# A change to a kernel

A Trainium2 kernel in Tile. Each change is traced through the code before it is run; then its result is given, and at the end why.

## The inputs

From the reference program:

~~~python
D_MODEL = 1024
BATCH = 1
SEQ = 1024
DEPTH = 1
DEC_BATCH = 8
DEC_SEQ = 4
PAST_LEN = 8192
PAGE_SIZE = 128
MIX_WIDTH = D_MODEL
HGRN_WIDTH = MIX_WIDTH // 2
RET_WIDTH = MIX_WIDTH - HGRN_WIDTH
HGRN_HEADS = 4
HGRN_HEAD_DIM = HGRN_WIDTH // HGRN_HEADS
RET_HEADS = 4
RET_HEAD_DIM = RET_WIDTH // RET_HEADS
IN_SIZES = [HGRN_WIDTH] * 4 + [RET_WIDTH] * 4
IN_COLS = sum(IN_SIZES)
D_FF = ((8 * D_MODEL // 3 + 255) // 256) * 256
CHUNK = 64
ROPE_BASE = 10000.0
DEEPNORM_ALPHA = (2.0 * DEPTH) ** 0.25
DEEPNORM_BETA = (8.0 * DEPTH) ** -0.25
EPS = 1e-5
kernel_name = "hymba_hgrn2_retnet_deepnorm_step"
F32 = jnp.float32
_first_inputs = setup_inputs
_narrow_inputs = setup_inputs
~~~

The reference program's inputs, by name, type and shape:

~~~text
x_prompt: float32 [1, 1024, 1024]
x_sample: float32 [8, 4, 1024]
state_hgrn: float32 [1, 8, 4, 128, 128]
state_ret: float32 [1, 8, 4, 128, 128]
w_in: float32 [1, 1024, 4096]
lb_logits: float32 [2, 512]
hgrn_norm_g: float32 [1, 4, 128]
ret_norm_g: float32 [1, 4, 128]
w_out: float32 [1, 1024, 1024]
ln1_g: float32 [1, 1024]
ln1_b: float32 [1, 1024]
w_gate: float32 [1, 1024, 2816]
w_up: float32 [1, 1024, 2816]
w_down: float32 [1, 2816, 1024]
ln2_g: float32 [1, 1024]
ln2_b: float32 [1, 1024]
~~~

## The kernel

This version passes the check below.

~~~python
from collections import deque
from contextlib import ExitStack
import numpy as np
import concourse.bass as bass
import concourse.tile as tile
from concourse import mybir
F32 = mybir.dt.float32
F32R = mybir.dt.float32r
I32 = mybir.dt.int32
U8 = mybir.dt.uint8
AF = mybir.ActivationFunctionType
ALU = mybir.AluOpType
P = 128
D = 1024
KT = D // P
NP = 1024
NS = 8
TS = 4
ND = NS * TS
T = NP + ND
C = 128
NCH = NP // C
H = 4
FF = 2816
NF = FF // P
CW = 352
NC3 = T // CW
PAST = 8192
RR = 1.1
RA = 1.3
RB = 1.5
RO = 1.4
RF = 2.0
CHB = [(0, 400), (400, 400), (800, 256)]
CBM = 400
W2 = (6, 5)
PC = 7
XG = (1, 3)
XS = 5
W1 = ((1, 2), (1, 2), (1, 2))
QB = 2
TP = 2
PM = (2, 5)
PS = 3
ALPHA = 2.0 ** 0.25
EPS = 1e-5
MAGIC = float(0x5F3759DF)
LEVELS = [1, 2, 4, 8, 16, 32, 64]
SMALL = LEVELS[:5]
B32 = 32
GAM = [1.0 - 2.0 ** (-5 - h) for h in range(H)]
_CI = {}
def _consts():
    parts = []
    off = 0
    def put(name, a):
        nonlocal off
        a = np.asarray(a, np.float64).reshape(P, -1)
        _CI[name] = (off, a.shape[1])
        off += a.shape[1]
        parts.append(a)
    put("ident", np.eye(P))
    put("eye", np.tile(np.eye(B32), (P // B32, 1)))
    put("mean", np.full((P, P), 1.0 / D))
    j = np.arange(P)[:, None]
    i = np.arange(P)[None, :]
    put("dm", np.stack([(i >= j) * g ** (-(j + 1.0)) for g in GAM], 1))
    put("ku", np.stack([g ** (127.0 - np.arange(P)) for g in GAM], 1))
    c = np.ones((P, 2 * H, 9))
    for h, g in enumerate(GAM):
        c[:, H + h, :8] = (g ** (np.arange(P) + 1.0))[:, None]
    put("oc", c)
    put("oc2", c * c / P)
    t = np.arange(ND)
    put("crs", np.broadcast_to(np.stack([g ** (t % TS + 1.0) for g in GAM])[None], (P, H, ND)))
    js, is_ = t[:, None], t[None, :]
    dms = np.zeros((P, H, ND))
    for h, g in enumerate(GAM):
        dms[:ND, h] = ((js // TS == is_ // TS) & (is_ >= js)) * g ** np.maximum(is_ - js, 0.0)
    put("dms", dms)
    us = np.ones((P, H))
    for h, g in enumerate(GAM):
        us[:ND, h] = g ** (TS - 1.0 - t % TS)
    put("us", us)
    ms = np.zeros((P, NS))
    for p in range(96):
        ms[p, (p % ND) // TS] = 1.0
    put("ms", ms)
    put("mq", np.broadcast_to((np.arange(NS)[:, None] == t[None, :] // TS)[None], (P, NS, ND)))
    put("one", np.ones((P, 1)))
    cst = np.concatenate(parts, 1).astype(np.float32)
    masks = np.zeros((P, len(SMALL), 16), np.float32)
    for l, m in enumerate(SMALL):
        idx = [x for x in range(B32) if x & m]
        for q, x in enumerate(idx):
            for y in range(P):
                z = y % B32
                if not (z & m) and z // (2 * m) == x // (2 * m):
                    masks[y, l, q] = 1
    pos = np.concatenate([np.arange(NP), PAST + np.arange(ND) % TS]).astype(np.float32)
    half = P // 2
    inv = np.power(10000.0, (-np.arange(half, dtype=np.float32) / np.float32(half)).astype(np.float64)).astype(np.float32)
    ang = (pos[None, :] * inv[:, None]).astype(np.float32).astype(np.float64)
    cs = np.stack([np.concatenate([np.cos(ang)] * 2, 0), np.concatenate([-np.sin(ang), np.sin(ang)], 0)], 1)
    return cst, masks.reshape(P, -1), cs.astype(np.float32)
_CST, _MASKS, _CS = _consts()
def body(tc, ctx, a):
    nc = tc.nc
    V, S, G, PE = nc.vector, nc.scalar, nc.gpsimd, nc.tensor
    mul, add, sub = ALU.mult, ALU.add, ALU.subtract
    AX = mybir.AxisListType.X
    const = ctx.enter_context(tc.tile_pool(name="const", bufs=1))
    big = ctx.enter_context(tc.tile_pool(name="big", bufs=1))
    tmp = ctx.enter_context(tc.tile_pool(name="tmp", bufs=1))
    wp = ctx.enter_context(tc.tile_pool(name="wp", bufs=1))
    psb = {}
    def pj():
        return psb["p"].tile([P, 512], F32, tag="pj", name="pj", bufs=psb["pj"])
    def mx():
        return psb["p"].tile([P, 512], F32, tag="mx", name="mx", bufs=8 - psb["pj"])
    X = big.tile([P, 2, KT, T], F32R, name="X")
    cst = const.tile([P, a["cst"].shape[1]], F32, name="cst")
    masks = const.tile([P, len(SMALL), 16], U8, name="masks")
    par = const.tile([P, 2 * H + 4 * KT], F32, name="par")
    lbt = const.tile([P, 2, H], F32, name="lbt")
    wbar = const.tile([P, KT], F32, name="wbar")
    def K_(name):
        o, n = _CI[name]
        return cst[:, o:o + n]
    ident = K_("ident")
    gh = par[:, 0:2 * H]
    l1g, l1b, l2g, l2b = [par[:, 2 * H + i * KT:2 * H + (i + 1) * KT] for i in range(4)]
    side = deque()
    done = set()
    credit = [0.0]
    def step():
        while side:
            try:
                next(side[0][1])
                return True
            except StopIteration:
                done.add(side.popleft()[0])
        return False
    def drain(key):
        while key not in done and any(k == key for k, _ in side):
            step()
    def tick(rate):
        credit[0] += rate
        while credit[0] >= 1.0:
            credit[0] -= 1.0
            if not step():
                credit[0] = 0.0
    def split(hi, lo, src, eng=None):
        S.copy(hi, src)
        (eng or V).tensor_tensor(lo, src, hi.bitcast(F32), op=sub)
    def load_w(src, shape=(P, KT, P), ext=None, eng=None, cen=None):
        raw = wp.tile(list(shape), F32, tag="wr", name="wr", bufs=2)
        nc.sync.dma_start(raw, src)
        pool, t = (ext, "x") if ext is not None else (wp, "w")
        hi = pool.tile(list(shape), F32R, tag=t + "h", name=t + "h", bufs=3)
        lo = pool.tile(list(shape), F32R, tag=t + "l", name=t + "l", bufs=3)
        if cen is True:
            mn = tmp.tile([P, 1], F32, tag="mn", name="mn", bufs=2)
            V.tensor_reduce(mn, raw, axis=AX, op=add)
            V.tensor_scalar(mn, mn, -1.0 / shape[1], None, op0=mul)
            V.tensor_scalar(raw, raw, mn, None, op0=add)
        elif cen is not None:
            V.tensor_tensor(raw, raw, cen.unsqueeze(2).to_broadcast(list(shape)), op=sub)
        split(hi, lo, raw, eng or G)
        return hi, lo
    def newton(dst, var, n):
        y = tmp.tile([P, n], F32, tag="ny", name="ny", bufs=2)
        t = tmp.tile([P, n], F32, tag="nt", name="nt", bufs=2)
        V.tensor_scalar(y.bitcast(I32), var.bitcast(I32), 1, None, op0=ALU.logical_shift_right)
        V.tensor_scalar(y.bitcast(I32), y.bitcast(I32), -1.0, MAGIC, op0=mul, op1=add)
        for it in range(3):
            V.tensor_tensor(t, y, y, op=mul)
            V.scalar_tensor_tensor(t, t, -0.5, var, op0=mul, op1=mul)
            V.scalar_tensor_tensor(dst if it == 2 else y, t, 1.5, y, op0=add, op1=mul)
    def group(out, ls, rs, rate):
        n = len(ls) * 3
        i = 0
        for (lh, ll), (rh, rl) in zip(ls, rs):
            for l, r in ((lh, rh), (lh, rl), (ll, rh)):
                PE.matmul(out, l, r, start=(i == 0), stop=(i == n - 1))
                i += 1
            if i == n // 2:
                tick(rate)
        tick(rate)
    def wk(w):
        return [(w[0][:, k], w[1][:, k]) for k in range(KT)]
    def xk(c0, n):
        return [(X[:, 0, k, c0:c0 + n], X[:, 1, k, c0:c0 + n]) for k in range(KT)]
    with ExitStack() as ctxA:
        psb["p"] = ctxA.enter_context(tc.tile_pool(name="psa", bufs=1, space=bass.MemoryType.PSUM))
        psb["pj"] = 3
        pa = ctxA.enter_context(tc.tile_pool(name="pa", bufs=1))
        def slot(tag, bufs, shape=(P, T), dt=F32):
            return pa.tile(list(shape), dt, tag=tag, name=tag, bufs=bufs)
        q0, k0 = slot("q", 2), slot("k", 2)
        cs = [slot("f", 2) for _ in range(2)]
        xr = [slot(f"M{k}", 1) for k in range(KT)]
        w0 = wp.tile([P, KT, P], F32, tag="wr", name="wr", bufs=2)
        w0h = wp.tile([P, KT, P], F32R, tag="wh", name="wh", bufs=3)
        w0l = wp.tile([P, KT, P], F32R, tag="wl", name="wl", bufs=3)
        for i in range(2):
            ks = slice(4 * i, 4 * i + 4)
            nc.sync.dma_start(w0[:, ks], a["w_in"][4 * H][:, ks])
            split(w0h[:, ks], w0l[:, ks], w0[:, ks])
            for k in range(4 * i, 4 * i + 4):
                nc.sync.dma_start(xr[k][:, 0:CW], a["xT"][k, :, 0:CW])
                split(X[:, 0, k, 0:CW], X[:, 1, k, 0:CW], xr[k][:, 0:CW])
        pre = {4 * H: (w0h, w0l), 5 * H: load_w(a["w_in"][5 * H], eng=V)}
        for c in range(1, NC3):
            sl = slice(c * CW, (c + 1) * CW)
            for k in range(KT):
                nc.sync.dma_start(xr[k][:, sl], a["xT"][k, :, sl])
                split(X[:, 0, k, sl], X[:, 1, k, sl], xr[k][:, sl])
            cl = slice(0, CW) if c == 1 else slice(CW, T)
            for i in range(2):
                nc.sync.dma_start(cs[i][:, cl], a["cs"][:, i, cl])
        nc.sync.dma_start(cst, a["cst"])
        nc.sync.dma_start(par, a["par"])
        lraw = pa.tile([P, 2, H], F32, name="lraw")
        nc.sync.dma_start(lraw, a["lb"])
        mraw = pa.tile([P, len(SMALL) * 16], F32, name="mraw")
        nc.sync.dma_start(mraw, a["masks"])
        V.tensor_copy(masks.rearrange("p l n -> p (l n)"), mraw)
        mxl = pa.tile([P, H], F32, name="mxl")
        V.tensor_tensor(mxl, lraw[:, 0], lraw[:, 1], op=ALU.max)
        V.tensor_tensor(lraw, lraw, mxl.unsqueeze(1).to_broadcast([P, 2, H]), op=sub)
        S.activation(lraw, lraw, AF.Exp)
        V.tensor_tensor(mxl, lraw[:, 0], lraw[:, 1], op=add)
        V.reciprocal(mxl, mxl)
        V.tensor_tensor(lbt[:, 0], lraw[:, 0], mxl, op=mul)
        V.tensor_scalar(lbt[:, 1], lbt[:, 0], -1.0, 1.0, op0=mul, op1=add)
        rate = [RR]
        def proj(mt):
            w = pre.pop(mt) if mt in pre else load_w(a["w_in"][mt])
            for c in range(NC3):
                out = pj()[:, :CW]
                group(out, wk(w), xk(c * CW, CW), rate[0])
                yield slice(c * CW, (c + 1) * CW), out
        def sigt():
            return pa.tile([P, CW], F32, tag="sg", name="sg", bufs=3)
        vt = {}
        def proj_v(g, pair):
            ws = [load_w(a["w_v"][g * 2 + pair, kh], (P, 4, 256), eng=V if g and not pair else None) for kh in range(2)]
            v0, v1 = slot("v", 3, (P, NCH, P)), slot("v", 3, (P, NCH, P))
            vs = pa.tile([ND, 256], F32, tag="vs", name="vs", bufs=1)
            vst = pa.tile([96, 256], F32R, tag="vst", name="vst", bufs=1)
            wv = [(ws[k // 4][0][:, k % 4], ws[k // 4][1][:, k % 4]) for k in range(KT)]
            for w in range(NCH + 1):
                if w % 2 == 0:
                    bank = pj()
                out = bank[:, (w % 2) * 256:(w % 2) * 256 + 256]
                group(out, xk(w * C if w < NCH else T - C, C), wv, rate[0] * 0.72)
                if w % 2 == 1:
                    b4 = bank.rearrange("p (w h d) -> p w h d", w=2, h=2)
                    for hh, v in enumerate((v0, v1)):
                        S.copy(v[:, w - 1:w + 1], b4[:, :, hh])
            S.copy(vs, bank[P - ND:P, :256])
            S.copy(vst[0:ND], vs)
            S.copy(vst[2 * ND:3 * ND], vs)
            V.tensor_tensor(vst[ND:2 * ND], vs, vst[0:ND].bitcast(F32), op=sub)
            for hh, v in enumerate((v0, v1)):
                vt[g, 2 * pair + hh] = (v, vs[:, hh * P:(hh + 1) * P], vst[:, hh * P:(hh + 1) * P])
        qf = {}
        def proj_hqf(h):
            q, k, f = slot("q", 2), slot("k", 2), slot("f", 2)
            for sl, out in proj(h):
                sg = sigt()
                S.activation(sg, out, AF.Sigmoid)
                V.tensor_tensor(q[:, sl], out, sg, op=mul)
            for sl, out in proj(H + h):
                sg = sigt()
                S.activation(sg, out, AF.Sigmoid)
                V.tensor_scalar(f[:, sl], sg, lbt[:, 1, h:h + 1], lbt[:, 0, h:h + 1], op0=mul, op1=add)
                sg = sigt()
                S.activation(sg, out, AF.Sigmoid, scale=-1.0)
                V.tensor_scalar(k[:, sl], sg, lbt[:, 1, h:h + 1], None, op0=mul)
            qf[0, h] = (q, k, f)
        def proj_rqk(h):
            q, k = (q0, k0) if h == 0 else (slot("q", 2), slot("k", 2))
            gens = [(proj(4 * H + h), q, 1.0), (proj(5 * H + h), k, P ** -0.5)]
            for gen, dst, sc in gens * NC3 if h == 0 else [x for x in gens for _ in range(NC3)]:
                sl, out = next(gen)
                sw = sigt()
                S.activation(sw[0:64], out[64:128], AF.Copy, scale=sc)
                S.activation(sw[64:128], out[0:64], AF.Copy, scale=sc)
                t1 = pa.tile([P, CW], F32, tag="t1", name="t1", bufs=2)
                V.scalar_tensor_tensor(t1, out, sc, cs[0][:, sl], op0=mul, op1=mul)
                G.tensor_tensor(sw, sw, cs[1][:, sl], op=mul)
                V.tensor_tensor(dst[:, sl], t1, sw, op=add)
            qf[1, h] = (q, k, None)
        M = {}
        def gate(g, h):
            drain((g, h))
            m = M[g, h]
            for sl, out in proj((3 if g == 0 else 7) * H + h):
                sg = sigt()
                S.activation(sg, out, AF.Sigmoid)
                V.tensor_tensor(sg, out, sg, op=mul)
                V.tensor_tensor(m[:, sl], m[:, sl], sg, op=mul)
        hat = []
        def hgrn_scores(q, k, f, ats):
            if not hat:
                hat.append(slot("at", 1, (P, NCH, C)))
                G.memset(hat[0], 0.0)
            at = hat[0]
            ain = slot("ain", 1, (P, NCH, B32))
            eye = K_("eye")
            for l, m in enumerate([0] + LEVELS):
                for hf in range(2):
                    c4 = range(4 * hf, 4 * hf + 4)
                    h4 = slice(4 * hf, 4 * hf + 4)
                    smp = hf == 1 and m < TS
                    a_ps = mx()
                    if m <= 16:
                        w = 16 if m else B32
                        def cols(t, o):
                            r = t[:, o:o + B32]
                            return r.rearrange("p (b t m) -> p b t m", t=2, m=m)[:, :, 1] if m else r
                        def into(p0, o):
                            r = a_ps[p0:p0 + B32, o:o + w]
                            return r.rearrange("p (b m) -> p b m", m=m) if m else r
                        for c in c4:
                            for b in range(4):
                                o = c * C + b * B32
                                PE.matmul(into(B32 * b, (c % 4) * w), k[:, o:o + B32], cols(q, o), start=True, stop=True)
                        if smp:
                            PE.matmul(into(0, 4 * w), k[:, NP:T], cols(q, NP), start=True, stop=True)
                    elif m == 32:
                        for c in c4:
                            for b in (0, 2):
                                o = c * C + b * B32
                                PE.matmul(a_ps[B32 * b:B32 * b + B32, (c % 4) * B32:(c % 4 + 1) * B32],
                                          k[:, o:o + B32], q[:, o + B32:o + 2 * B32], start=True, stop=True)
                    else:
                        for c in c4:
                            o = c * C
                            PE.matmul(a_ps[0:64, (c % 4) * 64:(c % 4 + 1) * 64], k[:, o:o + 64], q[:, o + 64:o + C], start=True, stop=True)
                    c0, c1 = hf * (NP // 2), (T if smp else (hf + 1) * (NP // 2))
                    if m == 0:
                        V.tensor_tensor(q[:, c0:c1], q[:, c0:c1], f[:, c0:c1], op=mul)
                        V.tensor_tensor(ain[:, h4], a_ps[:, 0:4 * B32].rearrange("p (c i) -> p c i", c=4),
                                        eye.unsqueeze(1).to_broadcast([P, 4, B32]), op=mul)
                        if smp:
                            V.tensor_tensor(ats, a_ps[:ND, 4 * B32:5 * B32], eye[:ND], op=mul)
                        yield
                        continue
                    qv, kv, fv = [t[:, c0:c1].rearrange("p (b t m) -> p b t m", t=2, m=m) for t in (q, k, f)]
                    n2 = (c1 - c0) // (2 * m)
                    V.tensor_tensor(qv[:, :, 1], qv[:, :, 1], fv[:, :, 0, 0:1].to_broadcast([P, n2, m]), op=mul)
                    V.tensor_tensor(kv[:, :, 0], kv[:, :, 0], fv[:, :, 1, 0:1].to_broadcast([P, n2, m]), op=mul)
                    V.tensor_tensor(fv[:, :, 0, 0], fv[:, :, 0, 0], fv[:, :, 1, 0], op=mul)
                    if m <= 16:
                        mk = masks[:, l - 1].rearrange("p (b m) -> p b m", m=m)
                        V.copy_predicated(
                            ain[:, h4].rearrange("p c (b t m) -> p c b t m", t=2, m=m)[:, :, :, 1],
                            mk.unsqueeze(1).to_broadcast([P, 4, 16 // m, m]),
                            a_ps[:, 0:64].rearrange("p (c b m) -> p c b m", c=4, m=m))
                        if smp:
                            V.copy_predicated(ats.rearrange("p (b t m) -> p b t m", t=2, m=m)[:, :, 1], mk[:ND],
                                              a_ps[:ND, 64:80].rearrange("p (b m) -> p b m", m=m))
                    elif m == 32:
                        for b in (0, 2):
                            r = slice(B32 * b, B32 * b + B32)
                            S.copy(at[r, h4, B32 * (b + 1):B32 * (b + 2)], a_ps[r, 0:4 * B32].rearrange("p (c i) -> p c i", c=4))
                    else:
                        S.copy(at[0:64, h4, 64:C], a_ps[0:64, 0:256].rearrange("p (c i) -> p c i", c=4))
                    yield
            for b in range(4):
                r = slice(B32 * b, B32 * b + B32)
                (S.copy if b % 2 else V.tensor_copy)(at[r, :, r], ain[r])
            return at
        def ret_scores(h, q, k, ats, qs):
            at = slot("at", 1, (P, NCH, C))
            dm = K_("dm").rearrange("p (h i) -> p h i", h=H)[:, h]
            for b in range(2):
                a_ps = mx()
                for c in range(4):
                    cc = slice((4 * b + c) * C, (4 * b + c + 1) * C)
                    PE.matmul(a_ps[:, c * C:(c + 1) * C], k[:, cc], q[:, cc], start=True, stop=True)
                V.tensor_tensor(at[:, 4 * b:4 * b + 4], a_ps.rearrange("p (c i) -> p c i", c=4),
                                dm.unsqueeze(1).to_broadcast([P, 4, C]), op=mul)
                yield
            s_ps = mx()
            PE.matmul(s_ps[:ND, :ND], k[:, NP:T], q[:, NP:T], start=True, stop=True)
            V.tensor_tensor(ats, s_ps[:ND, :ND], K_("dms").rearrange("p (h i) -> p h i", h=H)[:ND, h], op=mul)
            G.tensor_tensor(qs, q[:, NP:T], K_("crs").rearrange("p (h i) -> p h i", h=H)[:, h], op=mul)
            return at
        def mixer(g, h):
            q, k, f = qf.pop((g, h))
            gi = g * H + h
            ss = slot("ss", 1, (P, NS, P))
            nc.sync.dma_start(ss, a["st"][g][0, :, h].rearrange("s d e -> d s e"))
            ats = pa.tile([ND, ND], F32, tag="ats", name="ats", bufs=1)
            vb = []
            if g == 0:
                at = yield from hgrn_scores(q, k, f, ats)
                qs = q[:, NP:T]
            else:
                qs = pa.tile([P, ND], F32, tag="qs", name="qs", bufs=1)
                at = yield from ret_scores(h, q, k, ats, qs)
            v, vs, vst = vt.pop((g, h))
            for b in range(2):
                vb.append(pa.tile([96, 4, P], F32R, tag="vb", name="vb", bufs=2))
                G.tensor_tensor(vb[b], vst.bitcast(F32).unsqueeze(1).to_broadcast([96, 4, P]),
                                K_("ms")[:96, 4 * b:4 * b + 4].unsqueeze(2).to_broadcast([96, 4, P]), op=mul)
            qm = pa.tile([P, NS, ND], F32, tag="qm", name="qm", bufs=1)
            G.tensor_tensor(qm, qs.unsqueeze(1).to_broadcast([P, NS, ND]), K_("mq").rearrange("p (s i) -> p s i", s=NS), op=mul)
            tk = slot("tk", 1, (P, NCH, P))
            for b in range(2):
                t_ps = mx()
                for c in range(4):
                    PE.transpose(t_ps[:, c * C:(c + 1) * C], k[:, (4 * b + c) * C:(4 * b + c + 1) * C], ident)
                S.activation(tk[:, 4 * b:4 * b + 4], t_ps.rearrange("p (c d) -> p c d", c=4), AF.Copy,
                             scale=1.0 if g == 0 else K_("ku")[:, h:h + 1])
                yield
            s_ps = mx()
            PE.transpose(s_ps[:ND, :P], k[:, NP:T], ident)
            ks = pa.tile([ND, P], F32, tag="ks", name="ks", bufs=1)
            kst = pa.tile([96, P], F32R, tag="kst", name="kst", bufs=1)
            S.activation(ks, s_ps[:ND, :P], AF.Copy, scale=1.0 if g == 0 else K_("us")[:ND, h:h + 1])
            S.copy(kst[0:ND], ks)
            S.copy(kst[ND:2 * ND], ks)
            V.tensor_tensor(kst[2 * ND:3 * ND], ks, kst[0:ND].bitcast(F32), op=sub)
            st = slot("S", 1, (P, NCH, P))
            for b in range(2):
                d_ps = mx()
                for c in range(4):
                    PE.matmul(d_ps[:, c * P:(c + 1) * P], tk[:, 4 * b + c], v[:, 4 * b + c], start=True, stop=True)
                for c in range(4):
                    cc = 4 * b + c
                    if cc == 0:
                        V.tensor_copy(st[:, 0], d_ps[:, 0:P])
                    else:
                        dec = f[:, cc * C:cc * C + 1] if g == 0 else float(GAM[h] ** C)
                        V.scalar_tensor_tensor(st[:, cc], st[:, cc - 1], dec, d_ps[:, c * P:(c + 1) * P], op0=mul, op1=add)
                yield
            nc.sync.dma_start(a["so"][g][0, 0, h], st[:, NCH - 1])
            os_ps = mx()
            PE.matmul(os_ps[:ND, :P], ats, vs, start=True, stop=False)
            for s in range(NS):
                PE.matmul(os_ps[:ND, :P], qm[:, s], ss[:, s], start=False, stop=(s == NS - 1))
            ot = slot("tk", 1, (P, NCH, P))
            ots = pa.tile([ND, P], F32, tag="ots", name="ots", bufs=1)
            sq = pa.tile([P, NCH + 1], F32, tag="sq", name="sq", bufs=2)
            V.memset(sq[:, NCH:NCH + 1], 0.0)
            S.activation(ots, os_ps[:ND, :P], AF.Square)
            V.tensor_reduce(sq[:ND, NCH:NCH + 1], ots, axis=AX, op=add)
            yield
            o_ps = []
            for b in range(2):
                o = mx()
                o_ps.append(o)
                for c in range(4):
                    cc = 4 * b + c
                    PE.matmul(o[:, c * P:(c + 1) * P], at[:, cc], v[:, cc], start=True, stop=(cc == 0))
                    if cc:
                        PE.matmul(o[:, c * P:(c + 1) * P], q[:, cc * C:(cc + 1) * C], st[:, cc - 1], start=False, stop=True)
                S.activation(ot[:, 4 * b:4 * b + 4], o.rearrange("p (c d) -> p c d", c=4), AF.Square)
                V.tensor_reduce(sq[:, 4 * b:4 * b + 4], ot[:, 4 * b:4 * b + 4], axis=AX, op=add)
                yield
            V.tensor_tensor(sq, sq, K_("oc2").rearrange("p (h c) -> p h c", c=9)[:, gi], op=mul)
            V.tensor_scalar(sq, sq, EPS, None, op0=add)
            rs = pa.tile([P, NCH + 1], F32, tag="rs", name="rs", bufs=2)
            newton(rs, sq, NCH + 1)
            if g == 1:
                V.tensor_tensor(rs, rs, K_("oc").rearrange("p (h c) -> p h c", c=9)[:, gi], op=mul)
            for b in range(2):
                V.tensor_tensor(ot[:, 4 * b:4 * b + 4], o_ps[b].rearrange("p (c d) -> p c d", c=4),
                                rs[:, 4 * b:4 * b + 4].unsqueeze(2).to_broadcast([P, 4, P]), op=mul)
            V.tensor_scalar(ots, os_ps[:ND, :P], rs[:ND, NCH:NCH + 1], None, op0=mul)
            for b in range(2):
                d_ps = mx()
                PE.matmul(d_ps, kst, vb[b].rearrange("p s e -> p (s e)"), start=True, stop=True)
                if g == 0:
                    for s in range(4):
                        s4 = 4 * b + s
                        V.scalar_tensor_tensor(ss[:, s4], ss[:, s4], f[:, NP + TS * s4:NP + TS * s4 + 1],
                                               d_ps[:, s * P:(s + 1) * P], op0=mul, op1=add)
                else:
                    V.scalar_tensor_tensor(ss[:, 4 * b:4 * b + 4], ss[:, 4 * b:4 * b + 4], float(GAM[h] ** TS),
                                           d_ps.rearrange("p (s e) -> p s e", s=4), op0=mul, op1=add)
                yield
            nc.sync.dma_start(a["sso"][g][0, :, h].rearrange("s d e -> d s e"), ss)
            yield
            m = slot(f"M{gi}", 1)
            M[g, h] = m
            gsc = gh[:, gi:gi + 1]
            for b in range(2):
                t_ps = mx()
                for c in range(4):
                    PE.transpose(t_ps[:, c * C:(c + 1) * C], ot[:, 4 * b + c], ident)
                S.activation(m[:, 4 * b * C:(4 * b + 4) * C], t_ps, AF.Copy, scale=gsc)
                yield
            t_ps = mx()
            PE.transpose(t_ps[:, :ND], ots, ident[:ND, :ND])
            S.activation(m[:, NP:T], t_ps[:, :ND], AF.Copy, scale=gsc)
        def mix(g, h):
            rate[0] = RR if g else RA
            side.append(((g, h), mixer(g, h)))
        proj_rqk(0)
        proj_v(1, 0)
        mix(1, 0)
        proj_rqk(1)
        mix(1, 1)
        proj_rqk(2)
        proj_v(1, 1)
        mix(1, 2)
        proj_rqk(3)
        mix(1, 3)
        proj_hqf(0)
        proj_v(0, 0)
        mix(0, 0)
        proj_hqf(1)
        mix(0, 1)
        gate(1, 0)
        proj_hqf(2)
        proj_v(0, 1)
        mix(0, 2)
        gate(1, 1)
        proj_hqf(3)
        mix(0, 3)
        gate(1, 2)
        gate(1, 3)
        gate(0, 0)
        for k in range(KT):
            wrow = wp.tile([P, KT, P], F32, tag="wr", name="wr", bufs=2)
            nc.sync.dma_start(wrow.rearrange("p k n -> p (k n)"), a["w_or"][k])
            V.tensor_reduce(wbar[:, k:k + 1], wrow.rearrange("p k n -> p (k n)"), axis=AX, op=add)
        V.tensor_scalar(wbar, wbar, 1.0 / D, None, op0=mul)
        gate(0, 1)
        gate(0, 2)
        gate(0, 3)
        for c in range(NC3):
            sl = slice(c * CW, (c + 1) * CW)
            for gi in range(2 * H):
                split(X[:, 0, gi, sl], X[:, 1, gi, sl], M[gi // H, gi % H][:, sl])
    with ExitStack() as ctxB:
        psb["p"] = ctxB.enter_context(tc.tile_pool(name="psb", bufs=1, space=bass.MemoryType.PSUM, reuse_waits="tile"))
        psb["pj"] = 3
        pb = ctxB.enter_context(tc.tile_pool(name="pb", bufs=1, reuse_waits="tile"))
        Y = pb.tile([P, KT, T], F32, name="Y")
        def tt(tag, n, bufs=2):
            return pb.tile([P, CBM], F32, tag=tag, name=tag, bufs=bufs)[:, :n]
        def windows(n):
            return list(range(0, n - P, P)) + [n - P]
        def spread(rs, n):
            rb = mx()[:, :n]
            for j, o in enumerate(windows(n)):
                PE.matmul(rb[:, P * j:min(P * j + P, n)], rs[:, j:j + 1].to_broadcast([P, P]), ident[:, P * j - o:P], start=True, stop=True)
            return rb
        def rstd(parts, n):
            offs = windows(n)
            nw = len(offs)
            vp = mx()
            for j, o in enumerate(offs):
                for i, s2 in enumerate(parts):
                    PE.matmul(vp[:, j:j + 1], s2[:, o:o + P], K_("one"), start=(i == 0), stop=(i == len(parts) - 1))
            var = tmp.tile([P, 4], F32, tag="var", name="var", bufs=2)
            V.tensor_scalar(var[:, :nw], vp[:, :nw], 1.0 / D, EPS, op0=mul, op1=add)
            rs = tmp.tile([P, 4], F32, tag="rs3", name="rs3", bufs=2)
            newton(rs[:, :nw], var[:, :nw], nw)
            return rs
        def norm(c, g, b, final, w1=1, w2=2):
            c0, n = CHB[c]
            sl = slice(c0, c0 + n)
            yield
            s2, sb = tt("s2", n), tt("s2", n)
            for m in range(KT):
                y = Y[:, m, sl]
                acc, eng = (sb, G) if m < PS else (s2, V)
                if m in (0, PS):
                    S.activation(acc, y, AF.Square)
                else:
                    q2 = tt("q2", n)
                    S.activation(q2, y, AF.Square)
                    eng.tensor_tensor(acc, acc, q2, op=add)
                if m % 2:
                    yield
            if PS:
                V.tensor_tensor(s2, s2, sb, op=add)
            for _ in range(w1):
                yield
            rs = rstd([s2], n)
            for _ in range(w2):
                yield
            rb = spread(rs, n)
            rbs = tt("mus", n, bufs=1)
            with tc.high_priority(offset=500):
                S.copy(rbs, rb)
            for m in range(KT):
                y = Y[:, m, sl]
                if m in PM:
                    G.tensor_tensor(y, y, rbs, op=mul)
                else:
                    V.tensor_tensor(y, y, rb, op=mul)
                S.activation(y, y, AF.Identity, bias=b[:, m:m + 1], scale=g[:, m:m + 1])
                if final:
                    nc.sync.dma_start(a["yT"][m, :, sl], y)
                else:
                    split(X[:, 0, m, sl], X[:, 1, m, sl], y, G if m % 2 else V)
                if m % 2 and m < KT - 1:
                    yield
        def mean(zs, n):
            mu = mx()[:, :n]
            PE.matmul(mu, K_("mean"), zs, start=True, stop=True)
            mc = tt("mc", n, bufs=1)
            S.copy(mc, mu)
            return mc
        def center(c):
            c0, n = CHB[c]
            sl = slice(c0, c0 + n)
            zs = tt("zs", n)
            for m in range(1, KT):
                G.tensor_tensor(zs, Y[:, 0, sl] if m == 1 else zs, Y[:, m, sl], op=add)
                yield
            mc = mean(zs, n)
            yield
            for m in range(KT):
                G.tensor_tensor(Y[:, m, sl], Y[:, m, sl], mc, op=sub)
                yield
        def norm_tail(c, parts, g, b):
            c0, n = CHB[c]
            sl = slice(c0, c0 + n)
            rb = spread(rstd(parts, n), n)
            for m in range(KT):
                y = Y[:, m, sl]
                V.tensor_tensor(y, y, rb, op=mul)
                if m % 2:
                    S.activation(y, y, AF.Identity, bias=b[:, m:m + 1], scale=g[:, m:m + 1])
                else:
                    V.tensor_scalar(y, y, g[:, m:m + 1], b[:, m:m + 1], op0=mul, op1=add)
                nc.sync.dma_start(a["yT"][m, :, sl], y)
        wo = {}
        def xload(c, m, zs):
            sl = slice(CHB[c][0], sum(CHB[c]))
            nc.sync.dma_start(Y[:, m, sl], a["xT"][m, :, sl])
            if m:
                G.tensor_tensor(zs, Y[:, 0, sl] if m == 1 else zs, Y[:, m, sl], op=add)
        def xsub(c, zs, after=()):
            n = CHB[c][1]
            sl = slice(CHB[c][0], sum(CHB[c]))
            mc = mean(zs, n)
            for m in range(KT):
                y = Y[:, m, sl]
                if m in after:
                    V.scalar_tensor_tensor(y, mc, -ALPHA, y, op0=mul, op1=add)
                else:
                    (G if m in XG else V).tensor_tensor(y, y, mc, op=sub)
        zx = [tt("zs", n) for _, n in CHB[:2]]
        for m in range(KT):
            xload(0, m, zx[0])
        def oproj(c, ms):
            c0, n = CHB[c]
            sl = slice(c0, c0 + n)
            if c == 1:
                zx.append(tt("zs", CHB[2][1]))
            for i, m in enumerate(ms):
                if m not in wo:
                    wo[m] = load_w(a["w_out"][m], ext=pb if m % 2 else None, cen=wbar)
                    wo.pop(m - 6 if c % 2 == 0 else m + 6, None)
                if c < NC3 - 1:
                    xload(c + 1, i, zx[c + 1])
                out = pj()[:, :n]
                group(out, wk(wo[m]), xk(c0, n), RO)
                V.scalar_tensor_tensor(Y[:, m, sl], Y[:, m, sl], ALPHA, out, op0=mul, op1=add)
                if c == 0 and i == XS:
                    xsub(0, zx[0], ms[:i + 1])
            if c < NC3 - 1:
                xsub(c + 1, zx[c + 1])
            side.append((("n1", c), norm(c, l1g, l1b, False, *W1[c])))
        for c in range(NC3):
            oproj(c, list(range(KT))[::1 - 2 * (c % 2)])
        def gu(i, wg, wu, c, hs, mid=None, eng=None):
            po = []
            for w in (wg, wu):
                out = mx()[:, :CHB[c][1]]
                group(out, wk(w), xk(*CHB[c]), RF)
                po.append(out)
                if mid and w is wg:
                    mid()
            sg = tt("sg2", CHB[c][1])
            hh, hl = hs[c]
            with tc.high_priority(offset=500):
                S.activation(sg, po[0], AF.Silu)
                V.tensor_tensor(sg, sg, po[1], op=mul)
                split(hh[:, i], hl[:, i], sg, eng)
        def down(c, wd, hs, first, squares=None, tail=False):
            sl = slice(CHB[c][0], sum(CHB[c]))
            outs = {}
            def half(m, i):
                if i == 0:
                    outs[m] = (pj() if m < 3 or not tail else mx())[:, :CHB[c][1]]
                ms = slice(m * P, (m + 1) * P)
                n = 0
                for w, h in ((0, 0), (0, 1), (1, 0)):
                    PE.matmul(outs[m], wd[i][w][:, ms], hs[c][h][:, i], start=(i == 0 and n == 0), stop=(i == 1 and n == 2))
                    n += 1
            for m in range(5 if tail else 0):
                half(m, 0)
            for m in range(KT):
                if m not in outs:
                    half(m, 0)
                half(m, 1)
                y = Y[:, m, sl]
                with tc.high_priority(offset=500):
                    if first:
                        V.scalar_tensor_tensor(y, y, ALPHA, outs[m], op0=mul, op1=add)
                    else:
                        V.tensor_tensor(y, y, outs[m], op=add)
                    if squares is not None:
                        squares(m, y)
                tick(RF / 2)
        NPAIR = NF // 2
        pend = None
        for p in range(NPAIR):
            ts = (2 * p, 2 * p + 1)
            hs = [None] * NC3
            def halloc(c):
                hs[c] = tuple(pb.tile([P, 2, CBM], F32R, tag=n, name=n, bufs=4)[:, :, :CHB[c][1]] for n in ("hh", "hl"))
            if p == 0:
                ws = [(load_w(a["w_gate"][t], ext=e), load_w(a["w_up"][t], ext=e)) for t, e in zip(ts, (None, pb))]
                for c in range(NC3):
                    halloc(c)
                    drain(("n1", c))
                    for i, (wg, wu) in enumerate(ws):
                        gu(i, wg, wu, c, hs)
            elif p < NPAIR - 1:
                for i, t in enumerate(ts):
                    wg, wu = load_w(a["w_gate"][t]), load_w(a["w_up"][t])
                    for c in range(NC3):
                        if i == 0:
                            halloc(c)
                        gu(i, wg, wu, c, hs)
                        if pend:
                            for cc in range(NC3):
                                down(cc, *pend)
                            if p == PC + 1:
                                for cc in range(NC3):
                                    side.append((("c", cc), center(cc)))
                            pend = None
            else:
                ws = [(load_w(a["w_gate"][t], ext=e), load_w(a["w_up"][t], ext=e)) for t, e in zip(ts, (None, pb))]
                wd = [load_w(a["w_down"][t], (P, D), ext=e, cen=True) for t, e in zip(ts, (None, pb))]
                def fin(c):
                    if c < NC3 - 1:
                        down(c, wd, hs, False)
                        side.append((("n2", c), norm(c, l2g, l2b, True, *(W2 if c else (1, 2)))))
                        return
                    n = CHB[c][1]
                    s2, parts = tt("s2", n), []
                    def squares(m, y):
                        q2 = s2 if m == 0 else tt("q2", n, bufs=QB)
                        S.activation(q2, y, AF.Square)
                        if 0 < m < KT - TP:
                            V.tensor_tensor(s2, s2, q2, op=add)
                        else:
                            parts.append(q2)
                    down(c, wd, hs, False, squares, True)
                    while step():
                        pass
                    norm_tail(c, parts, l2g, l2b)
                for c in range(NC3):
                    halloc(c)
                    for i, (wg, wu) in enumerate(ws):
                        def mid(c=c):
                            if c:
                                fin(c - 1)
                        gu(i, wg, wu, c, hs, mid if i == 0 else None, G if c + i < NC3 else None)
                        if pend and i == 0:
                            for cc in range(NC3):
                                down(cc, *pend)
                            pend = None
                fin(NC3 - 1)
                break
            wd = [load_w(a["w_down"][t], (P, D), ext=pb, cen=p > PC or None) for t in ts]
            pend = (wd, hs, p == 0)
_OUT = {
    "yT": (KT, P, T),
    "hp": (1, 1, H, P, P),
    "rp": (1, 1, H, P, P),
    "hs": (1, NS, H, P, P),
    "rs": (1, NS, H, P, P),
}
def _layout(inputs):
    f = lambda n: np.asarray(inputs[n])
    c = np.ascontiguousarray
    x = np.concatenate([f("x_prompt").reshape(NP, D), f("x_sample").reshape(ND, D)], 0)
    w_in = f("w_in")[0]
    w4 = w_in.reshape(KT, P, 8, 512)
    wv = np.stack([w4[:, :, 2], w4[:, :, 6]], 0).reshape(2, 2, 4, P, 2, 256)
    col = lambda n: f(n).reshape(-1, P).T
    ins = {
        "xT": c(x.T).reshape(KT, P, T),
        "w_in": c(w_in.reshape(KT, P, 32, P).transpose(2, 1, 0, 3)),
        "w_v": c(wv.transpose(0, 4, 1, 3, 2, 5)).reshape(4, 2, P, 4, 256),
        "w_out": c(f("w_out")[0].reshape(KT, P, KT, P).transpose(2, 1, 0, 3)),
        "w_or": c(f("w_out")[0].reshape(KT, P, D)),
        "w_gate": c(f("w_gate")[0].reshape(KT, P, NF, P).transpose(2, 1, 0, 3)),
        "w_up": c(f("w_up")[0].reshape(KT, P, NF, P).transpose(2, 1, 0, 3)),
        "w_down": c(f("w_down")[0].reshape(NF, P, D)),
        "lb": c(f("lb_logits").reshape(2, H, P).transpose(2, 0, 1)),
        "par": c(np.concatenate([col("hgrn_norm_g"), col("ret_norm_g"), col("ln1_g"), col("ln1_b"), col("ln2_g"), col("ln2_b")], 1)),
        "sh": c(f("state_hgrn")),
        "sr": c(f("state_ret")),
        "cst": _CST,
        "masks": _MASKS,
        "cs": _CS,
    }
    return ins
def _program(ins):
    import concourse.bacc as _bacc
    nc = _bacc.Bacc("TRN2", target_bir_lowering=False, num_devices=1)
    a = {n: nc.dram_tensor(f"in_{n}", v.shape, mybir.dt.from_np(v.dtype), kind="ExternalInput").ap() for n, v in ins.items()}
    for n, s in _OUT.items():
        a["o_" + n] = nc.dram_tensor(f"out_{n}", s, F32, kind="ExternalOutput").ap()
    a["st"] = [a["sh"], a["sr"]]
    a["so"] = [a["o_hp"], a["o_rp"]]
    a["sso"] = [a["o_hs"], a["o_rs"]]
    a["yT"] = a["o_yT"]
    with tile.TileContext(nc, schedule_with_timeline_sim=True) as tc, ExitStack() as ctx:
        body(tc, ctx, a)
    return nc
def kernel(**inputs):
    from concourse.bass_utils import run_bass_kernel_spmd as _run
    ins = _layout(inputs)
    nc = _program(ins)
    r = _run(nc, [{f"in_{n}": v for n, v in ins.items()}], core_ids=[0]).results[0]
    y = r["out_yT"].reshape(D, T).T
    yp = np.ascontiguousarray(y[:NP]).reshape(1, NP, D)
    ys = np.ascontiguousarray(y[NP:]).reshape(NS, TS, D)
    return yp, ys, r["out_hp"], r["out_rp"], r["out_hs"], r["out_rs"]
~~~

## The check

Each version is built for the chip and then run in the instruction-level simulator with its race detector on. The run must end, and the outputs must be finite and agree with the reference within bounds. A version can fail by a data race, a semaphore race, a deadlock, NaN or inf, wrong values, a read of memory that it has not written, or a refusal by the build. The simulator fills memory that was never written with NaN and refuses most reads of bytes that still belong to an earlier tile. Tile gives a tile its slot at its first write; tiles of one tag take their slots in the order in which the code first writes them, while other ready work may be reordered; a deadlock over slots is found when the kernel is built.

## Change 1, to the kernel above

~~~diff
--- before.py
+++ after.py
@@ -35,6 +35,10 @@
 CBM = 400
 W2 = (6, 5)
 PC = 7
+LP1 = 0
+LP2 = 0
+MID = True
+HP = 500
 XG = (1, 3)
 XS = 5
 W1 = ((1, 2), (1, 2), (1, 2))
@@ -585,12 +589,14 @@
                 V.tensor_tensor(s2, s2, sb, op=add)
             for _ in range(w1):
                 yield
-            rs = rstd([s2], n)
+            with tc.high_priority(offset=LP1):
+                rs = rstd([s2], n)
             for _ in range(w2):
                 yield
-            rb = spread(rs, n)
+            with tc.high_priority(offset=LP2):
+                rb = spread(rs, n)
             rbs = tt("mus", n, bufs=1)
-            with tc.high_priority(offset=500):
+            with tc.high_priority(offset=HP):
                 S.copy(rbs, rb)
             for m in range(KT):
                 y = Y[:, m, sl]
@@ -685,7 +691,7 @@
                     mid()
             sg = tt("sg2", CHB[c][1])
             hh, hl = hs[c]
-            with tc.high_priority(offset=500):
+            with tc.high_priority(offset=HP):
                 S.activation(sg, po[0], AF.Silu)
                 V.tensor_tensor(sg, sg, po[1], op=mul)
                 split(hh[:, i], hl[:, i], sg, eng)
@@ -707,7 +713,7 @@
                     half(m, 0)
                 half(m, 1)
                 y = Y[:, m, sl]
-                with tc.high_priority(offset=500):
+                with tc.high_priority(offset=HP):
                     if first:
                         V.scalar_tensor_tensor(y, y, ALPHA, outs[m], op0=mul, op1=add)
                     else:
@@ -744,6 +750,7 @@
                                     side.append((("c", cc), center(cc)))
                             pend = None
             else:
+                ctxB.enter_context(tc.manual_schedule(engines={mybir.EngineType.PE,mybir.EngineType.DVE,mybir.EngineType.Activation,mybir.EngineType.Pool}))
                 ws = [(load_w(a["w_gate"][t], ext=e), load_w(a["w_up"][t], ext=e)) for t, e in zip(ts, (None, pb))]
                 wd = [load_w(a["w_down"][t], (P, D), ext=e, cen=True) for t, e in zip(ts, (None, pb))]
                 def fin(c):
@@ -768,13 +775,15 @@
                     halloc(c)
                     for i, (wg, wu) in enumerate(ws):
                         def mid(c=c):
-                            if c:
+                            if c and MID:
                                 fin(c - 1)
                         gu(i, wg, wu, c, hs, mid if i == 0 else None, G if c + i < NC3 else None)
                         if pend and i == 0:
                             for cc in range(NC3):
                                 down(cc, *pend)
                             pend = None
+                    if not MID and c < NC3 - 1:
+                        fin(c)
                 fin(NC3 - 1)
                 break
             wd = [load_w(a["w_down"][t], (P, D), ext=pb, cen=p > PC or None) for t in ts]
~~~

### Trace

1. Hunks in order.
 - Constants: `LP1 = 0`, `LP2 = 0`, `MID = True`, `HP = 500`.
 - `norm`: `rstd` and `spread` are wrapped in `tc.high_priority(offset=0)`. The `rbs` copy takes offset `HP`, which is 500. PSUM tag `mx` and `tmp` tags `var`, `rs3`, `ny`, `nt` are involved, with no shape change.
 - `gu` and `down`: 500 becomes `HP`, the same number.
 - Last pair (`else:` branch): `ctxB.enter_context(tc.manual_schedule(engines={PE, DVE, Activation, Pool}))` stands before the `load_w` calls. It covers everything traced afterwards until `ctxB` closes, tags `wr`, `wh`, `wl`, `xh`, `xl`, `pj`, `mx`, `sg2`, `hh`, `hl`, `s2`, `q2` among it.
 - `mid` gains `and MID`, and `if not MID and c < NC3 - 1: fin(c)` is added.

2. Constants and offsets. `HP` equals the old literal. An offset of 0 asks for no stated shift, and priorities touch no operand. `rs` and `rb` are assigned inside `with` blocks, and Python keeps them bound afterwards, so `spread(rs, n)` and `S.copy(rbs, rb)` read what they read before. No fault.

3. `MID`. With True, `if c and MID` is `if c`, and the added `if not MID` never runs. `fin(0)` runs in `mid` at c=1, `fin(1)` at c=2, and `fin(2)` after the loop. Identical traced code.

4. `manual_schedule`. Its implementation is not printed. From its name and its engine set, these four engines are emitted in the written order instead of by the priority heap. SP, which issues the DMAs, is not in the set. Does the written order of the last pair work without reordering? The slots have to be walked.

5. Tag `xh`/`xl` in pool `pb`, `bufs=3`. For p = 1..9, `wd = [load_w(a["w_down"][t], (P, D), ext=pb, ...) for t in ts]` takes two `x` tiles per pair, while gate and up use the `w` tag. NPAIR = 22 // 2 = 11, so the last pair is p = 10. On entry, `pend` holds the p = 9 `wd`: call its tiles A and B (t = 18, 19). The p = 8 pair was consumed by `down(cc, *pend)` inside p = 9, so exactly one `x` slot is free or about to be.

6. Loads at p = 10, in written order:
 - wg20: `e=None`, tag `w`.
 - wu20: tag `w`.
 - wg21: `e=pb`, tag `x`, takes the third slot.
 - wu21: tag `x`, needs A's slot.
 - wd20: tag `w`, third `w` slot.
 - wd21: tag `x`, needs B's slot.
 The `w` tag: p = 9 used wg18, wu18, wg19, wu19. Their matmuls are all written before p = 10, so those slots free without help from later code.

7. When is A released? Its readers are the matmuls `PE.matmul(outs[m], wd[i][w][:, ms], hs[c][h][:, i], ...)` in `down(cc, *pend)`. At p = 10 that call comes after `gu(i, wg, wu, c, hs, ...)` for c=0, i=0, under `if pend and i == 0:`. So A's last read is written after wu21's first write, `S.copy(hi, src)`. Does this alone close a cycle? Not yet: PE is a separate stream, and could reach those matmuls while Activation waits.

8. PE by hand. `gu` at c=0, i=0 needs wg20 and wu20, whose hi copies precede wu21's on Activation and whose lo parts precede it on Pool. Its outputs are two `mx` tiles of 8 − 3 = 5. PE gets through it. Then `down(0, *pend)` takes `pj()` for each m (`tail=False`), and `pj` has 3 buffers. m = 0, 1, 2 fill them. m = 3 needs m = 0's bank, released by the DVE instruction `V.tensor_tensor(y, y, outs[m], op=add)`. A is read for all m = 0..7 and all three chunks, 24 outputs, so DVE has to serve at least 21 of them before A's last read can issue.

9. DVE by hand in written order. Before the first of those adds stand:
 - `V.tensor_reduce(mn, raw, ...)` and two `tensor_scalar` for wd20, then for wd21 (`cen=True`).
 - In `gu`, `V.tensor_tensor(sg, sg, po[1], op=mul)`, which reads `sg` written by the Activation `AF.Silu`.
 The Silu is written after wu21's `S.copy(hi, src)`. Activation is kept in written order, so the Silu cannot run while that copy waits for A's slot. DVE's multiply therefore waits, and DVE is kept in written order too, so the `down` adds behind it wait.

10. A second closing of the same loop: `wr` has `bufs=2`. The raws go wg20, wu20, wg21, wu21, wd20, wd21. wd21's raw reuses wu21's buffer, which is free only after wu21's `S.copy` and the Pool subtraction. The `tensor_reduce` on wd21's raw precedes the `down` adds on DVE and waits for that as well. Having the DMA engine outside the set does not help, because the slot itself is not released.

11. Cycle: wu21's hi copy (Activation) → A's release → all pending `down` matmuls (PE) → `pj` banks → `down` adds (DVE) → `gu` multiply (DVE order) → Silu (Activation order) → wu21's hi copy. Could `tc.high_priority(offset=HP)` break it? It lifted Silu, multiply and adds ahead of the loads in the free scheduler. An engine kept in written order cannot use that lift. The earlier version got through because Silu and adds were ready work that could pass the blocked weight copy.

12. Could wu21 avoid A's slot? `xh` has three slots, with wg21, A and B live. `hh`/`hl` are other tags. No fourth slot exists.

13. Remaining region. `fin`, `norm` and `norm_tail` come later and are not reached. No operand or dtype changes, so no new legality or space question arises. Races are not a concern at this point, since Tile still draws the dependencies.

14. Weighing. The knobs are inert. The one active change is written order on four engines, and that order puts a slot-waiting copy ahead of the work that frees the slot, on every timing. The build is expected to find the cycle. The remaining doubt is that `manual_schedule`'s exact meaning is not printed. Forecast: deadlock over the `xh` slot in the last pair.

Verdict before the run: it deadlocks (chance of passing: 10 in 100).

### Result

The version deadlocked.

~~~text
DeadlockException: Deadlock detected!
Tile wr_12548 (needed by I-12549, InstDMACopy from kernel.py::162) is waiting for a slot of tag 'wr' (without tag= or offset=, a tile's tag is its name) of pool 'wp' (bufs=2); all of that tag's slots are held by wr_12532, wr_12538.
Tile xh_12534 (needed by I-12536, InstTensorCopy from kernel.py::158) is waiting for a slot of tag 'xh' (without tag= or offset=, a tile's tag is its name) of pool 'pb' (bufs=3); all of that tag's slots are held by xh_12494, xh_12504, xh_12528.
Tile pj_12639 (needed by I-12640, InstMatmult from kernel.py::707) is waiting for a slot of tag 'pj' (without tag= or offset=, a tile's tag is its name) of pool 'psb' (bufs=3); all of that tag's slots are held by pj_12615, pj_12623, pj_12631.
If the tiles on a line above must be live at the same time, raise bufs= for their tag or give some of them another tag.
  line 840, in kernel: nc = _program(ins)
  line 834, in _program: with tile.TileContext(nc, schedule_with_timeline_sim=True) as tc, ExitStack() as ctx:
~~~

## Trying a fix

Steps 5 to 11 found this fault. xh_12534 is wu21's hi tile; xh_12494 and xh_12504 are A and B, xh_12528 is wg21. wr_12548 is wd21's raw, behind wr_12532 and wr_12538. pj_12639 is the fourth pending down output, behind pj_12615, pj_12623 and pj_12631.

~~~diff
--- before.py
+++ after.py
@@ -752,6 +752,5 @@
             else:
                 ctxB.enter_context(tc.manual_schedule(engines={mybir.EngineType.PE,mybir.EngineType.DVE,mybir.EngineType.Activation,mybir.EngineType.Pool}))
-                ws = [(load_w(a["w_gate"][t], ext=e), load_w(a["w_up"][t], ext=e)) for t, e in zip(ts, (None, pb))]
-                wd = [load_w(a["w_down"][t], (P, D), ext=e, cen=True) for t, e in zip(ts, (None, pb))]
+                ws = [(load_w(a["w_gate"][t], ext=e), load_w(a["w_up"][t])) for t, e in zip(ts, (None, pb))]
                 def fin(c):
                     if c < NC3 - 1:
@@ -783,4 +782,5 @@
                                 down(cc, *pend)
                             pend = None
+                            wd = [load_w(a["w_down"][t], (P, D), ext=pb, cen=True) for t in ts]
                     if not MID and c < NC3 - 1:
                         fin(c)
~~~

The three w slots take wg20, wu20 and wu21, and wg21 takes the free x slot. Both down weights are now written after the last reads of A and B, and before fin(0). Walked in written order, mx reaches at most four of five, hh and hl four of four, and q2 and s2 two of two. The remaining risk is how manual_schedule treats the side generators and the earlier, freely ordered instructions. Chance of passing: 83 in 100.

The patched version passed the check.

The run confirms that the patched version gets past the slot cycle and meets the check; it was not run on a chip, and neither hunk was tested alone. The patch cures the fault: `manual_schedule` keeps its four engines and its place. It gives up writing the `w_down` loads ahead of `down(cc, *pend)`. Another place to mend is `bufs=3` of `xh` and `xl`, if space allows; one more slot would not do, because wd21's hi copy also stands ahead of the Silu, so A, B, wg21, wu21 and wd21 need five. That was not run.

## Why change 1 failed

On engines held to written order, a copy that waits for a slot must not stand, in its engine's order, ahead of work that the slot's release depends on, directly or through other engines. A last reader written later on another engine is harmless if nothing it waits for stands behind the copy. The rule comes from the message (slots all held) and the code's written order. What `manual_schedule` does is not printed, but the stuck tiles fit strict order. The same load lines stand in the original kernel, where the scheduler could run the Silu and the adds past the blocked copy.

On a chip. The build stops while the instructions are being ordered, so no program exists and nothing reaches a chip.

The trace in hindsight. The forecast of a deadlock was right, and by the right cause. Steps 7 to 11 decided it. Step 4 guessed the meaning of `manual_schedule` from its name, and the results support that guess: the failing order deadlocked, and the patched version passed with the same engines held. Step 11's account of how the earlier version got through, with Silu and adds passing the blocked copy, is likely, but rests on scheduler code not printed. The run of the patched version showed no second fault.

To carry over. When a change fixes engines to written order, walk each tag whose slots are full at that point or fill up in the code written after it. Follow what the release of the needed slot waits for, engine by engine, and check that none of it stands behind the write that needs the slot, or behind work that waits for that write.
